# A change to a kernel

A Trainium2 kernel in raw Bass. Each change is traced through the code before it is run; then its result is given, and at the end why.

## The inputs

From the reference program:

~~~python
D_MODEL = 1024
BATCH = 1
SEQ = 512
DEPTH = 1
SSM_GROUP = 16
SSM_WIDTH = D_MODEL // 2
SSM_GROUPS = SSM_WIDTH // SSM_GROUP
SSM_STATE = 64
CONV_WIDTH = D_MODEL
CONV_K = 3
D_FF = 4 * D_MODEL
NORM_EPS = 1e-6
DT_MIN = 1e-3
DT_MAX = 1e-1
SPLIT_SIZES = (SSM_WIDTH, CONV_WIDTH, CONV_WIDTH, CONV_WIDTH, D_MODEL, D_MODEL)
IN_COLS = sum(SPLIT_SIZES)
SPLIT_POINTS = tuple(int(v) for v in np.cumsum(SPLIT_SIZES)[:-1])
CTX_LEN = 256
GRID_W = 64
MIX_W = D_MODEL
F_W = MIX_W // 2
F_GROUPS = 4
F_GROUP_W = F_W // F_GROUPS
DN_W = MIX_W - F_W
DN_HEADS = 4
DK = DN_W // DN_HEADS
DV = DN_W // DN_HEADS
QK_W = DN_HEADS * DK
V_W = DN_HEADS * DV
CONV_CH = 2 * QK_W + V_W
W_IN = F_W + CONV_CH + V_W + 4 * DN_HEADS
CHUNK = 64
N_GROUPS = 4
EXPERTS_PER_GROUP = 8
N_EXPERTS = N_GROUPS * EXPERTS_PER_GROUP
TOP_K = 2
D_EXPERT = D_MODEL // 2
MOE_BLOCK = 128
EPS = 1e-6
_drawn_inputs = setup_inputs
def setup_inputs(seed=0):
    out = dict(first_inputs(seed))
    for name, value in second_inputs(seed + 1).items():
        if name != "x":
            out[name + "_2"] = value
    return out
def setup_inputs(seed=0):
    import zlib
    import numpy as np
    out = dict(_drawn_inputs(seed))
    spreads = {}
    factors = {'lam_re': 64.0,
     'lam_im': 30.208,
     'log_dt': 28.752,
     'ssm_b_re': 39.779,
     'ssm_b_im': 31.544,
     'ssm_c_re': 38.712,
     'ssm_c_im': 40.552,
     'conv_b': 4.546,
     'norm_mlp_g': 2.725,
     'ctx_2': 5.347,
     'c_ctx_2': 8.0,
     'b_mod_2': 4.131,
     'norm1_g_2': 7.313,
     'onorm_g_2': 8.0,
     'norm2_g_2': 4.418,
     'b_group_2': 8.0,
     'b_router_2': 25.938,
     'final_g_2': 8.456}
    for name, (base, spread) in spreads.items():
        noise = np.random.default_rng([zlib.crc32(name.encode()), seed]).standard_normal(out[name].shape)
        drawn = base * np.exp(spread * noise) if base else spread * noise
        out[name] = __import__('jax').numpy.asarray(drawn.astype(out[name].dtype))
    for name, factor in factors.items():
        out[name] = (out[name] * factor).astype(out[name].dtype)
    return out
~~~

## The kernel

This version passes the check below. Parts that the changes do not touch are left out, as marked.

~~~python
from contextlib import ExitStack
import concourse.bass as bass
import numpy as np
from concourse import mybir
F32 = mybir.dt.float32
I32 = mybir.dt.int32
ALU = mybir.AluOpType
ACT = mybir.ActivationFunctionType
AXX = mybir.AxisListType.X
P = 128
D = 1024
T = 512
TC = 256
KD = D // P
KT = T // P
EPS = 1e-6
# ... lines 17 to 19 left out
NJ = 16
F_FF = 4096
H = 4
NE = 32
# ... lines 24 to 33 left out
BLOCKS = [(q, b, RANK_ROWS[r]) for q, r in enumerate(RANK_AT) for b in range(RANK_BLOCKS[r])]
# ... lines 35 to 41 left out
NBO = min(n for n, b in enumerate(BLOCKS) if b[0] == QO)
W_SLOT = (32, 16, 80, 96, 128, 48, 0, 112)
# ... lines 44 to 50 stand in the diff
CO = {}
_n = 0
for _name, _w in (("ident", P), ("ones", P), ("up", P), ("lo", P), ("up_s", P), ("bdu", P), ("bdl", P),
# ... lines 54 to 77 left out
def dense_plan():
    units = []
    def unit(name, groups):
        units.append((name, groups))
# ... lines 82 to 95 left out
    unit("wo0", "DDDD")
    unit("wo1", "DDDD")
    unit("-n2", "AD" * 4)
# ... lines 99 to 109 stand in the diff
            if (h, q) == (1, 2):
                unit("-mc", "D")
                unit("-mb", "D" * 8)
# ... lines 113 to 123 left out
    unit("-gs", "DD")
    unit("-ot", "DDDD")
    unit("wp0", "")
# ... lines 127 to 132 stand in the diff
        (0, 3): (("kk", 3),), (0, 4): (("kq", 3),), (0, 5): (("ktok", 0),), (0, 6): (("vtok", 0), ("ktok", 3)),
        (0, 7): (("vtok", 3), ("ktok", 1)), (0, 8): (("vtok", 1), ("ktok", 2), ("vtok", 2)),
# ... lines 135 to 226 left out
class Count:
    def __init__(self, sem):
        self.sem, self.n = sem, 0
    def done(self, eng, ins):
        self.n += 1
        ins.then_inc(self.sem, 1)
        eng.wait_ge(self.sem, self.n)
def program(nc, a, out):
    units = dense_plan()
    names = [u for u, _ in units if u[0] != "-"]
    first_group, total = {}, 0
# ... lines 238 to 240 left out
        first_group[name] = total
# ... lines 242 to 245 left out
    last_group = {n: first_group[n] + len(ev) for n, ev in units}
# ... lines 247 to 252 left out
    with ExitStack() as ctx:
# ... lines 254 to 256 left out
        def sem(name):
            if name not in sems:
                sems[name] = ctx.enter_context(nc.semaphore(name))
            return sems[name]
        K1 = 256
# ... lines 262 to 268 stand in the diff
        VT = at(104, 8).rearrange("p (c t) -> p c t", c=4)
        CT = at(112, 8).rearrange("p (c t) -> p c t", c=4)
        YB = at(120, 16).rearrange("p (c t) -> p c t", c=KD)
        GC = at(136, 16).rearrange("p (c t) -> p c t", c=KD)
        xn = at(120, 16).rearrange("p (k d) -> p k d", k=KT)
        H1 = at(104, 32).rearrange("p (c t) -> p c t", c=16)
# ... lines 275 to 286 left out
        n2g = at(92, 4)
        modb = at(168, 16)
        ctr = at(80, 8).rearrange("p (k d) -> p k d", k=2)
        xn3 = at(136, 16).rearrange("p (k d) -> p k d", k=KT)
        hcT = at(96, 8).rearrange("p (c t) -> p c t", c=KD)
# ... lines 292 to 313 left out
        R_ = [at(144 + 2 * s, 2) for s in range(2)]
# ... lines 315 to 319 left out
        rawc = at(190, 3)[:, 0:516].rearrange("p (b x) -> p b x", b=2)
# ... lines 321 to 328 left out
        S = at(164, 4).rearrange("p (d h e) -> p d h e", d=2, h=H)
# ... lines 330 to 337 left out
        YO = [at(160 + 2 * s, 2) for s in range(2)]
# ... lines 339 to 347 left out
        YP = at(168, 4).rearrange("p (h n) -> p h n", h=2)
# ... lines 349 to 364 left out
        st = sb("st", [P, 8, 8])
        mc = sb("mc", [P, 4, 8])
# ... lines 367 to 375 left out
        wr = rowsf[:, 0:KD * 36].rearrange("p (k n) -> p k n", k=KD)
        rb = rowsf[:, KD * 36:KD * 36 + 36]
        flat = sm[:].rearrange("p a b -> p (a b)")
# ... lines 379 to 381 left out
        gfb = at(184, 4)
        PB = [ctx.enter_context(nc.psum_tensor(f"pb{n}", [P, 512], F32)) for n in range(8)]
        col = lambda t, n: c1[:, t, n:n + 1]
        b_in_col = lambda n: col(0, n)
        conv_w_col = lambda k, c: col(0, 44 + 8 * k + c)
# ... lines 387 to 398 stand in the diff
                return k8, cols(w_in, 0)
# ... lines 400 to 404 left out
            if name[:2] == "wo":
                return k8, cols(a["w_out"][0], 512 * h)
            if name in ("ga", "gb"):
                return k4, a["w_glu_" + name[1]][0].rearrange("(k p) n -> p k n", p=P)
# ... lines 409 to 417 stand in the diff
                return slot[:, 0:3 * T].rearrange("p (k n) -> p k n", k=3), a["dft_t"].rearrange("(k p) n -> p k n", p=P)
            if name[:2] == "wp":
                return k8, cols(a["w_out_2"][0], 512 * h)
            if name[:3] == "mod":
                return k8, cols(a["w_mod_2"][0], 512 * int(name[3:]))
            raise KeyError(name)
        W = {n: unit_view(n)[0] for n in names}
# ... lines 425 to 439 stand in the diff
        def unit_evacuated(eng, name):
            evacuated(eng, last_group[name] - 1)
        def act_loads(act):
# ... lines 443 to 452 left out
            row_loads.append((ldt[:], a["log_dt"][0].rearrange("(j g) -> j g", g=2)))
# ... lines 454 to 461 stand in the diff
                nc.scalar.activation(junk, src[:, k], ACT.Square, accum_out=st[:, 0, k:k + 1]).then_inc(
                    sem("squares"), 1)
                act.wait_ge(sem("squares"), SQUARES[tag] + k + 1)
        def dve_rstd(dve, chain, nk, width, tag, row=0):
            dve.wait_ge(sem("squares"), SQUARES[tag] + nk)
            chain.done(dve, nc.vector.tensor_scalar(st[:, 1, 0:nk], st[:, 0, 0:nk], 1.0 / width, EPS, ALU.mult, ALU.add))
            nc.vector.tensor_copy(st[:, 2, 0:nk], st[:, 1, 0:nk]).then_inc(sem("means"), 1)
            dve.wait_ge(sem("roots"), NORM[tag] + 1)
            chain.done(dve, nc.vector.reciprocal(st[:, 4, 0:nk], st[:, 3, 0:nk]))
        def act_root(act, nk, tag):
            act.wait_ge(sem("means"), NORM[tag] + 1)
            nc.scalar.activation(st[:, 3, 0:nk], st[:, 2, 0:nk], ACT.Sqrt).then_inc(sem("roots"), 1)
        def dve_scale_rows(dve, src, dst, nk, tag):
            for k in range(nk):
                nc.vector.tensor_scalar(dst[:, k], src[:, k], st[:, 4, k:k + 1], None, ALU.mult).then_inc(
                    sem("rows_scaled"), 1)
        def pe_turn(pe, src, nk, tag, first=0):
# ... lines 479 to 484 left out
                l.then_inc(sem("group_done"), 1)
        def act_turned(act, dst, nk, tag, scale, bias=None, first=0):
            for c in range(KD):
                g = first_group["-" + tag] + first + c
                act.wait_ge(sem("group_done"), g + 1)
                nc.scalar.activation(dst[:, c, 0:nk * P], PB[g % 4][:, 0:nk * P], ACT.Identity, scale=scale(c),
                                     bias=bias(c) if bias else 0.0).then_inc(sem("act_evac"), 1)
# ... lines 492 to 497 left out
            l.then_inc(sem("group_done"), 1)
        def pe_unit_T(pe, name, src, kn, cols=range(4), width=T):
            g0 = first_group[name]
            for i, m in enumerate(cols):
                pe_group(pe, g0 + i, PB[(g0 + i) % 4][:, 0:width], [W[name][:, k, m * P:(m + 1) * P] for k in range(kn)],
                         [src[:, k, 0:width] for k in range(kn)])
        def pe_unit_R(pe, name, src, kn, width=512):
            g0 = first_group[name]
            for k in range(KT):
                pe_group(pe, g0 + k, PB[(g0 + k) % 4][:, 0:width], [src[:, c, k * P:(k + 1) * P] for c in range(kn)],
                         [W[name][:, c, 0:width] for c in range(kn)])
        BETA, G, GCUM, EG, NEG, KDEC, ETOT = range(7)
# ... lines 510 to 513 left out
        def pe_mod(pe):
            pe.wait_ge(sem("mod_unit_used"), 12)
            g = first_group["-mc"]
            evacuated(pe, g - 4)
            for i in range(32):
                o = 128 * i if i < 16 else 6144 + 128 * (i - 16)
                l = nc.tensor.matmul(PB[g % 4][:, i:i + 1], modacc[:, o:o + P], ones[:, 0:1], start=True, stop=True)
            l.then_inc(sem("group_done"), 1)
            g = first_group["-mb"]
            for i in range(8):
                pe_group(pe, g + i, PB[(g + i) % 4][:], [ones], [modacc[:, 2048 + 512 * i:2560 + 512 * i]])
            pe.wait_ge(sem("rows_nc"), 2)
            pe_turn(pe, ctr, 2, "nc")
            unit_evacuated(pe, "-nc")
        def dve_mod(dve, ch, do, bank):
            STT, TT = nc.vector.scalar_tensor_tensor, nc.vector.tensor_tensor
            g = first_group["-mc"]
            ps = bank(g)
            mcf = mc[:].rearrange("p a b -> p (a b)")
            for i in range(2):
                ins = TT(mcf[:, 16 * i:16 * i + 16], ps[:, 16 * i:16 * i + 16], c1[:, 2, 16:32], ALU.add)
                if i:
                    ins.then_inc(sem("dve_evac"), 1)
                    evacuated(dve, g)
                else:
                    do(ins)
            for i in (1, 3):
                STT(mc[:, i], mc[:, i], 1.0, c1[:, 1, 116:124], ALU.add, ALU.mult).then_inc(sem("mc_ready"), 1)
            g = first_group["-mb"]
            dve.wait_ge(sem("bmod_loaded"), 32)
            for i in range(8):
                ps = bank(g + i)
                v = modb[:, 512 * i:512 * i + 512]
                TT(v, ps[:], v, ALU.add).then_inc(sem("dve_evac"), 1)
            evacuated(dve, g + 7)
            do(STT(modb[:, 2048:3072], modb[:, 2048:3072], 1.0, n2g, ALU.add, ALU.mult))
        by_eight = lambda x: x.rearrange("p (q c) -> p c q", c=KD)
        wp_bank = lambda k, h: PB[4 + k + 2 * h] if k < 2 else PB[WPG[k][h] % 4]
        def pe_second(pe):
# ... lines 553 to 568 left out
            l.then_inc(sem("group_done"), 1)
            for name in ("ik", "iv", "iq", "iz", "if"):
                loaded(pe, name)
                g0 = first_group[name]
                for i in range(last_group[name] - g0):
                    src, w = (xT, T) if i < 4 else (hcT, TC)
# ... lines 575 to 593 left out
                l.then_inc(sem("group_done"), 1)
# ... lines 595 to 598 left out
            l.then_inc(sem("group_done"), 1)
# ... lines 600 to 611 left out
                l.then_inc(sem("group_done"), 1)
# ... lines 613 to 619 left out
            l.then_inc(sem("group_done"), 1)
# ... lines 621 to 634 left out
            pe.wait_ge(sem("wr_loaded"), 64)
# ... lines 636 to 643 left out
                l.then_inc(sem("group_done"), 1)
# ... lines 645 to 649 left out
                    mixed_half(k, h, 4 if k < 2 else 0, 8).then_inc(sem("group_done"), 1)
# ... lines 651 to 657 left out
                    l.then_inc(sem("group_done"), 1)
# ... lines 659 to 674 left out
            nc.tensor.matmul(PB[g % 4][:, P:2 * P], ones, both, start=True, stop=True).then_inc(sem("group_done"), 1)
# ... lines 676 to 681 left out
        S_PE = [u for u in N_PE if u[0] in ("kk", "kq", "ktok", "vtok", "ks", "qs", "v", "su", "o")]
# ... lines 683 to 867 left out
                act.wait_ge(sem("group_done"), g + 1)
                act.wait_ge(sem("raw_zero"), 2 if i < 4 else 1)
# ... lines 870 to 875 left out
                nc.scalar.activation(dst, src, ACT.Copy).then_inc(sem("act_evac"), 1)
# ... lines 877 to 883 left out
                act.wait_ge(sem("group_done"), g + i + 1)
                nc.scalar.activation(gT[0:16, o:o + w], PB[(g + i) % 4][0:16, 0:w], ACT.Copy).then_inc(sem("act_evac"), 1)
# ... lines 886 to 905 left out
                act.wait_ge(sem("group_done"), g + 1)
# ... lines 907 to 914 left out
                act.wait_ge(sem("group_done"), g + 1)
# ... lines 916 to 922 left out
                act.wait_ge(sem("group_done"), g + 1)
                dst, src = (fy[:, i // 2, i % 2], PB[g % 4][:]) if i < 4 else (f_mid[0:1], PB[g % 4][0:1])
                nc.scalar.activation(dst, src, ACT.Copy).then_inc(sem("act_evac"), 1)
            for q in range(4):
                g = first_group["dft"] + q
                act.wait_ge(sem("group_done"), g + 1)
# ... lines 929 to 1034 left out
            V.tensor_copy(st[:, 6, 0:KT], st[:, 1, 0:KT]).then_inc(sem("means"), 1)
# ... lines 1036 to 1039 left out
            dve.wait_ge(sem("roots"), NORM["x1"] + 1)
# ... lines 1041 to 1043 left out
            V.memset(raw.rearrange("p b y x -> p (b y x)"), 0.0).then_inc(sem("raw_zero"), 1)
# ... lines 1045 to 1051 left out
                        ins.then_inc(sem("dve_evac"), 1)
# ... lines 1053 to 1094 left out
                STT(zT[:, c], tbuf[:, c % 2], 1.0, bank(g)[:], ALU.add, ALU.mult).then_inc(sem("dve_evac"), 1)
# ... lines 1096 to 1100 left out
                TT(fT[:, c, HALF + 1:T], ps[:, 1:HALF], fold[:, c, HALF - 1:0:-1], ALU.subtract).then_inc(sem("dve_evac"), 1)
# ... lines 1102 to 1105 left out
                TT(mixF[:, q, T - 1:HALF:-1], ps[:, 1:HALF], fold[:, q, 1:HALF], ALU.subtract).then_inc(sem("dve_evac"), 1)
# ... lines 1107 to 1114 left out
            V.tensor_copy(gsc, bank(g)[:, 0:16]).then_inc(sem("dve_evac"), 1)
# ... lines 1116 to 1120 left out
            TT(rb, bank(g + 1)[:, 0:36], rb, ALU.add).then_inc(sem("dve_evac"), 1)
# ... lines 1122 to 1125 left out
                STT(zT[:, h], bank(g)[:], col(1, 124), zT[:, h], ALU.mult, ALU.mult).then_inc(sem("dve_evac"), 1)
# ... lines 1127 to 1130 left out
                V.tensor_copy(lg[:, k], bank(LGG[k])[:, 0:36]).then_inc(sem("dve_evac"), 1)
# ... lines 1132 to 1136 left out
                    dve.wait_ge(sem("group_done"), g + 1)
                    TT(t, wp_bank(k, h)[:], modb[:, c], ALU.mult).then_inc(sem("dve_evac"), 1)
# ... lines 1139 to 1143 left out
            dve.wait_ge(sem("squares"), SQUARES["n5"] + KT)
            do(TS(st[:, 1, 0:KT], st[:, 0, 0:KT], 1.0 / D, EPS, ALU.mult, ALU.add))
            V.tensor_copy(st[:, 2, 0:KT], st[:, 1, 0:KT]).then_inc(sem("means"), 1)
            raw_logits(2)
            dve.wait_ge(sem("roots"), NORM["n5"] + 1)
# ... lines 1149 to 1307 left out
            sp.wait_ge(sem("group_done"), last_group["wp1"])
# ... lines 1309 to 1320 left out
                sp.dma_start(ldt[0:1, :], a["b_group_2"][:, 0:2]).then_inc(sem("ov_end"), 16)
# ... lines 1322 to 1367 left out
                        pool.wait_ge(sem("group_done"), last_group["if"])
# ... lines 1369 to 1625 left out
        def dve_experts(dve, do, between, first_only=False):
# ... lines 1627 to 1632 left out
            def gained(s, step, parts=2):
                x = XG[s].rearrange("p c n -> p (c n)")
                if parts == 4:
                    step(TT(view4(x), view4(PB[s][:]), quarters(8), ALU.mult))
                    return TT(view4(x), view4(x), quarters(0), ALU.add)
                x = view(x)
                step(TT(x, view(PB[s][:]), cols(8), ALU.mult))
                return TT(x, x, cols(0), ALU.add)
# ... lines 1641 to 1680 left out
                    def done(ins):
                        ins.then_inc(sem("ov_dve"), 1)
                        dve.wait_ge(sem("ov_dve"), b * 5 + i)
# ... lines 1684 to 1716 left out
                    sem("squares"), 1)
                act.wait_ge(sem("squares"), SQUARES["n5"] + k + 1)
                for i in range(2):
                    g = XTG[k][i]
                    act.wait_ge(sem("group_done"), g + 1)
                    if k >= 2 and i == 0:
                        act.wait_ge(sem("group_done"), LGG[k - 2] + 1)
                    nc.scalar.activation(x2T[k % 2][:, 4 * i:4 * i + 4].rearrange("p c t -> p (c t)"), PB[g % 4][:], ACT.Copy).then_inc(
                        sem("act_evac"), 1)
# ... lines 1726 to 1737 left out
            nc.scalar.activation(st[:, 6, 0:1], st[:, 7, 0:1], ACT.Sqrt).then_inc(sem("roots"), 1)
            act.wait_ge(sem("roots"), NORM["n6"] + 1)
# ... lines 1740 to 1742 left out
                    sem("squares"), 1)
                act.wait_ge(sem("squares"), SQUARES["n6"] + k + 1)
                nc.scalar.activation(st[:, 3, k:k + 1], st[:, 0, k:k + 1], ACT.Sqrt, scale=1.0 / D,
                                     bias=st[:, 7, 0:1]).then_inc(sem("roots"), 1)
# ... lines 1747 to 1778 left out
            V.tensor_copy(at(160, 8)[:, P * 11:P * 13], bank(g)[:, 0:2 * P]).then_inc(sem("dve_evac"), 1)
# ... lines 1780 to 1907 left out
            def between(n):
                if n in prepare:
                    prepare[n]()
                for j in ADD_AT.get(n, ()):
                    add_rows(j)
# ... lines 1913 to 1919 left out
                dve.wait_ge(sem("roots"), NORM["n6"] + k + 2)
# ... lines 1921 to 1931 left out
        def _(sp):
# ... lines 1933 to 1945 left out
        def _(pe):
# ... lines 1947 to 1995 left out
            for j, (name, m) in enumerate(SSM_PAIRS):
# ... lines 1997 to 2001 left out
                src = YB if name == "co0" else xT
# ... lines 2003 to 2029 left out
            for name in ("wo0", "wo1"):
                loaded(pe, name)
                pe_unit_R(pe, name, GC, KD)
            unit_evacuated(pe, "wo1")
# ... lines 2034 to 2051 stand in the diff
            act_loads(act)
            act.wait_ge(sem("x_loaded"), 16)
            act_squares(act, res, KT, at(136, 4), "n1")
            act_root(act, KT, "n1")
            act.wait_ge(sem("cols_turned"), 2)
            for t, n in enumerate((120, 125, 32)):
                nc.scalar.activation(c1[:, t, 0:n], PB[7][:, t * P:t * P + n], ACT.Copy).then_inc(sem("cols_ready"), 1)
            nc.scalar.activation(sm[:, 0], PB[7][:, 384:384 + NJ], ACT.Copy).then_inc(sem("ldt_col"), 1)
            act.wait_ge(sem("cols_ready"), 3)
            act_turned(act, xT, KT, "n1", lambda c: col(0, 76 + c))
            def group(g, dst, func=ACT.Identity, scale=1.0, bias=0.0):
                act.wait_ge(sem("group_done"), g + 1)
                nc.scalar.activation(dst, PB[g % 4][:], func, scale=scale, bias=bias).then_inc(sem("act_evac"), 1)
# ... lines 2065 to 2108 left out
            g0 = first_group["-n2"]
            for c in range(0, KD, 2):
# ... lines 2111 to 2131 stand in the diff
            act.dma_start(wr[:, :, 0:4], wr_src("w_group_2")).then_inc(sem("wr_loaded"), 16)
            act.dma_start(wr[:, :, 4:36], wr_src("w_router_2")).then_inc(sem("wr_loaded"), 16)
# ... lines 2134 to 2141 stand in the diff
                for n, src in enumerate((res, xn3)):
# ... lines 2143 to 2156 stand in the diff
        @block.vector
        def _(dve):
            V = nc.vector
            ch = Count(sem("dve_step"))
            TT, TS, STT = V.tensor_tensor, V.tensor_scalar, V.scalar_tensor_tensor
# ... lines 2162 to 2242 left out
            for r in range(2):
                for g in range(2):
                    rg = slice(64 * g, 64 * g + 64)
                    src = PB[4 + r][rg, :].rearrange("p (j g c) -> p j g c", j=NJ, g=2)[:, :, g]
# ... lines 2247 to 2295 left out
            def bank(g):
                dve.wait_ge(sem("group_done"), g + 1)
                return PB[g % 4]
            def conv(h, c):
                g = first_group[f"cv{h}"] + c
                ps = bank(g)
                evacuated(dve, first_group[f"cg{h}"] + c)
                STT(VT[:, c], ps[:], b_in_col(20 + 4 * h + c), VT[:, c], ALU.add, ALU.mult).then_inc(sem("dve_evac"), 1)
# ... lines 2304 to 2308 left out
            def conv_gate(h, c):
                g = first_group[f"bg{h}"] + c
                ps = bank(g)
                dve.wait_ge(sem("conv_done"), 4 * h + c + 1)
                STT(YB[:, 4 * h + c], ps[:], b_in_col(4 + 4 * h + c), CT[:, c], ALU.add, ALU.mult).then_inc(sem("dve_evac"), 1)
            def merge_conv(h, c):
                g = first_group[f"co{h}"] + c
                ps = bank(g)
                evacuated(dve, first_group[f"gc{h}"] + c)
                STT(GC[:, 4 * h + c], GC[:, 4 * h + c], 1.0, ps[:], ALU.add, ALU.mult).then_inc(sem("dve_evac"), 1)
# ... lines 2319 to 2334 left out
            for c in range(KD):
                ps = bank(g0 + 2 * c)
                evacuated(dve, g0 + 2 * c + 1)
                evacuated(dve, first_group[f"gs{c // 4}"] + c % 4)
                STT(at(112, 2), at(104 + 2 * (c % 2), 2), 1.0, ps[:], ALU.add, ALU.mult).then_inc(sem("dve_evac"), 1)
# ... lines 2340 to 2345 left out
            for h in range(2):
                for k in range(KT):
                    ps = bank(first_group[f"wo{h}"] + k)
                    v = res[:, k, 512 * h:512 * h + 512]
                    STT(v, ps[:], 0.125, v, ALU.mult, ALU.add).then_inc(sem("dve_evac"), 1)
# ... lines 2351 to 2353 left out
            do(TS(sc[:, 0], sc[:, 0], 0.5, None, ALU.mult))
# ... lines 2355 to 2360 stand in the diff
            def n3_rows(lo, hi, tag):
                dve.wait_ge(sem("squares"), SQUARES["n3"] + 2 * hi)
                do(TS(st[:, 1, lo:hi], st[:, 0, lo:hi], 1.0 / D, EPS, ALU.mult, ALU.add))
                do(TS(st[:, 6, lo:hi], st[:, 1, lo:hi], EPS, None, ALU.mult))
                STT(st[:, 2, lo:hi], st[:, 5, lo:hi], 1.0 / D, st[:, 6, lo:hi], ALU.mult, ALU.add).then_inc(sem("means"), 1)
                dve.wait_ge(sem("roots"), NORM[tag] + 1)
# ... lines 2367 to 2377 stand in the diff
                        if k == 0:
                            ins = TS(acc, W[name][:, k], s_col, None, ALU.mult)
                        else:
                            ins = STT(acc, W[name][:, k], s_col, acc, ALU.mult, ALU.add)
                        if k == KD - 1 and s == jobs[-1][0]:
                            ins.then_inc(sem("mod_unit_used"), 1)
                            dve.wait_ge(sem("mod_unit_used"), m + 1)
                        else:
# ... lines 2386 to 2419 stand in the diff
            TT = nc.gpsimd.tensor_tensor
            for r, w in enumerate(("ssm_b_re", "ssm_b_im")):
# ... lines 2422 to 2429 left out
            pc = Count(sem("pool_step"))
            for j in range(NJ):
                hi = lambda r: tab_h[:, r, j].unsqueeze(2).to_broadcast([P, 16, 32])
                lo = lambda r: tab_l[:, r, j].unsqueeze(1).to_broadcast([P, 16, 32])
# ... lines 2434 to 2437 left out
                for r, (x, y, op) in enumerate(((0, 1, ALU.subtract), (1, 0, ALU.add))):
                    pc.n += 1
                    TT(v(t0), hi(x), lo(0), ALU.mult).then_inc(pc.sem, 1)
                    pc.done(pool, TT(v(t1), hi(y), lo(1), ALU.mult))
                    ins = TT(rot[:, j % 2, r], t0, t1, op)
                    if r:
                        ins.then_inc(sem("rot_ready"), 1)
# ... lines 2445 to 2450 stand in the diff
        'ssm_c_im', 'ssm_d', 'w_glu_a', 'w_glu_b', 'conv_w', 'conv_b', 'w_conv_out', 'w_out', 'norm_mlp_g', 'w_ff1',
        'w_ff2', 'norm_final_g', 'c_2', 'ctx_2', 'c_ctx_2', 'w_mod_2', 'b_mod_2', 'norm1_g_2', 'w_in_2', 'conv_w_2',
# ... lines 2453 to 2470 left out
~~~

## The check

Each version is built for the chip and then run in the instruction-level simulator with its race detector on. The run must end, and the outputs must be finite and agree with the reference within bounds. A version can fail by a data race, a semaphore race, a deadlock, NaN or inf, wrong values, a read of memory that it has not written, or a refusal by the build. The simulator fills memory that was never written with NaN and refuses most reads of bytes that still belong to an earlier tile. The race detector takes semaphore waits and drains, with what follows from them, as order. Queue order serves between TensorE's matmuls and transposes, except in the row-tile case below; on another engine it does not order a compute instruction's write after an earlier compute instruction's read, whatever the distance. It also counts as data races, when nothing orders them, two engines on one PSUM bank and 32-partition quadrant, reads included; two matmuls from different row tiles of one tiling mode into one bank and quadrant; and two Pool instructions in which different Q7 cores both read or both write the same 16 partitions, the cores being counted from each operand's start partition. A wait on an engine's compute instruction covers its earlier compute instructions. Most reads of SBUF or PSUM bytes last written under another tensor's name are refused, padding included.

## Change 1, to the kernel above

~~~diff
--- before.py
+++ after.py
@@ -44,7 +44,8 @@
 EROWS = 576
 XROWS = EROWS * NE
 ZROWS = XROWS // 6
-RSLOTS = 4
+RSLOTS = 3
+FIXED_SLOT = {"wp0": 3, "wp1": 4}
 UNIT = 4096
 MAGIC = 12582912.0
 TWO_PI = 6.2831850051879883
@@ -99,11 +100,11 @@
     m = 0
     for h in range(2):
         for q in range(4):
-            unit(f"f1_{h}{q}", "AAAA")
+            unit(f"f1_{h}{q}", "")
             unit(f"mod{m}", "")
             m += 1
         for q in range(4):
-            unit(f"f2_{h}{q}", "DDDD")
+            unit(f"f2_{h}{q}", "")
             if m < 12:
                 unit(f"mod{m}", "")
                 m += 1
@@ -127,6 +128,15 @@
     unit("wp1", "DDDD" + "AAD" + "DD" + "AAD" + "DD" + "AAD" + "AAD")
     unit("-cn", "D")
     return units
+SEVEN = [f"f{f}_{h}{q}" for h in range(2) for f in (1, 2) for q in range(4)]
+VISITS = ("M1", "M2", "M6", "M5", "M3", "M7", "M4")
+def visit(name, m):
+    return 7 * SEVEN.index(name) + VISITS.index(m)
+SEVEN_DVE = {"f1": 7, "f2": 11}
+LAST_READ = {"f1": {"M2": 1, "M6": 2, "M5": 3, "M3": 4, "M7": 6, "M4": 7},
+             "f2": {"M2": 2, "M6": 3, "M5": 6, "M3": 7, "M7": 8, "M4": 11}}
+def seven_dve(name, step):
+    return sum(SEVEN_DVE[n[:2]] for n in SEVEN[:SEVEN.index(name)]) + step
 CHUNKS = ((4, 5, 0, 1, 2, 3), (5, 4, 3, 2, 1, 0))
 NPAIR = 6
 FILL = {(0, 0): (("ktok", 4), ("vtok", 4)), (0, 1): (("ktok", 5), ("vtok", 5)), (0, 2): (("kk", 0), ("kq", 0)),
@@ -262,7 +272,12 @@
         arena = sb("arena", [P, 193 * K1])
         def at(kib, kib_n):
             return arena[:, int(kib * K1):int((kib + kib_n) * K1)]
-        ring = [at(16 * s, 16) for s in range(RSLOTS)]
+        ring = [at(16 * s, 16) for s in range(RSLOTS)] + [at(48, 16), at(0, 16)]
+        quarter_of = lambda o: at(o, 4).rearrange("p (j c) -> p j c", j=4)
+        WS = [quarter_of(o) for o in (48, 52, 56)]
+        XS = [quarter_of(o) for o in (60, 96, 100)]
+        HS = {(0, 0): [quarter_of(o) for o in (168, 172, 176)], (0, 1): [quarter_of(o) for o in (180, 184, 188)],
+              (1, 0): [quarter_of(o) for o in (168, 172, 176)], (1, 1): [quarter_of(o) for o in (60, 188, 88)]}
         res = at(64, 16).rearrange("p (k d) -> p k d", k=KT)
         xT = at(80, 16).rearrange("p (c t) -> p c t", c=KD)
         U = at(96, 8).rearrange("p (c t) -> p c t", c=4)
@@ -387,12 +402,13 @@
         conv_b_col = lambda c: col(0, 68 + c)
         SSM_PAIRS = [(name, m) for name in ("cv0", "bg0", "cg1", "cv1", "bg1", "gc0", "gc1", "co0") for m in (0, 2)]
         block = ctx.enter_context(nc.Block())
+        def slot_of(name):
+            return FIXED_SLOT[name] if name in FIXED_SLOT else names.index(name) % RSLOTS
         def unit_view(name):
-            slot = ring[names.index(name) % RSLOTS]
+            slot = ring[slot_of(name)]
             cols = lambda w, c0, n=512: w[:, c0:c0 + n].rearrange("(k p) n -> p k n", p=P)
             k8 = slot.rearrange("p (k n) -> p k n", k=8)
             k4 = slot.rearrange("p (k n) -> p k n", k=4)
-            k16 = slot.rearrange("p (k n) -> p k n", k=16)
             h = int(name[-1]) if name[-1].isdigit() else 0
             w_in = a["w_in"][0]
             if name == "u":
@@ -409,9 +425,9 @@
             if name[:2] == "f1":
                 return k8, cols(a["w_ff1"][0], 2048 * int(name[3]) + 512 * int(name[4]))
             if name[:2] == "f2":
-                return k16, a["w_ff2"][0][2048 * int(name[3]):2048 * int(name[3]) + 2048,
-                                          256 * int(name[4]):256 * int(name[4]) + 256].rearrange(
-                                              "(k p) n -> p k n", p=P)
+                f0 = 2048 * int(name[3]) + 1024 * (int(name[4]) // 2)
+                return k8, a["w_ff2"][0][f0:f0 + 1024, 512 * (int(name[4]) % 2):512 * (int(name[4]) % 2) + 512].rearrange(
+                    "(k p) n -> p k n", p=P)
             if name in ("ik", "iv", "iq", "iz", "if"):
                 return k8, cols(a["w_in_2"][0], {"f": 0, "q": 512, "k": 1024, "v": 1536, "z": 2048}[name[1]])
             if name == "dft":
@@ -425,15 +441,24 @@
         mod_units = [n for n in names if n[:3] == "mod"]
         def load_unit(eng, name):
             dst, src = unit_view(name)
-            eng.dma_start(dst, src).then_inc(sem(f"unit_loaded{names.index(name) % RSLOTS}"), 16)
+            eng.dma_start(dst, src).then_inc(sem(f"unit_loaded{slot_of(name)}"), 16)
         def loaded(eng, name):
-            n = names.index(name)
-            eng.wait_ge(sem(f"unit_loaded{n % RSLOTS}"), 16 * (n // RSLOTS + 1))
+            n = 0 if name in FIXED_SLOT else names.index(name) // RSLOTS
+            eng.wait_ge(sem(f"unit_loaded{slot_of(name)}"), 16 * (n + 1))
         def freed(eng, name):
             if name in mod_units:
                 eng.wait_ge(sem("mod_unit_used"), mod_units.index(name) + 1)
+            elif name in SEVEN:
+                visited(eng, name, "M4")
             else:
                 eng.wait_ge(sem("group_done"), last_group[name])
+        def visited(eng, name, m):
+            eng.wait_ge(sem("seven_done"), visit(name, m) + 1)
+        def bank_free(eng, name, m):
+            if m == "M1":
+                eng.wait_ge(sem("seven_act"), SEVEN.index(name) + 1)
+            else:
+                eng.wait_ge(sem("seven_dve"), seven_dve(name, LAST_READ[name[:2]][m]))
         def evacuated(eng, g):
             e, n = groups[g]
             eng.wait_ge(sem({"A": "act_evac", "D": "dve_evac"}[e]), n + 1)
@@ -454,8 +479,135 @@
             for dst, src in row_loads:
                 act.dma_start(dst, src).then_inc(sem("rows_loaded"), 16)
         N_ROWS = 15
+        def quarters(x):
+            return {"11": x[:, 0:4, 0:256], "12": x[:, 0:4, 256:512], "21": x[:, 4:8, 0:256], "22": x[:, 4:8, 256:512]}
+        def left(x):
+            q = quarters(x)
+            return {"11": q["11"], "12": q["21"], "21": q["12"], "22": q["22"]}
+        def left_sums(tt, x, s, after):
+            l = left(x)
+            after(0, tt(s[0], l["21"], l["22"], ALU.add))
+            after(1, tt(s[1], s[0], l["11"], ALU.subtract))
+            after(2, tt(l["21"], l["11"], l["21"], ALU.subtract))
+            after(3, tt(s[2], l["12"], s[1], ALU.subtract))
+        def right_sums(tt, x, t, after):
+            r = quarters(x)
+            after(0, tt(t[0], r["12"], r["11"], ALU.subtract))
+            after(1, tt(t[1], r["22"], t[0], ALU.subtract))
+            after(2, tt(r["12"], r["22"], r["12"], ALU.subtract))
+            after(3, tt(t[2], r["21"], t[1], ALU.subtract))
+        def factors(m, x, s, y, t):
+            l, r = left(x), quarters(y)
+            return {"M1": (l["11"], r["11"]), "M2": (l["12"], r["21"]), "M3": (s[2], r["22"]), "M4": (l["22"], t[2]),
+                    "M5": (s[0], t[0]), "M6": (s[1], t[1]), "M7": (l["21"], r["12"])}[m]
+        def seven_bank(name, m):
+            return PB[4 + visit(name, m) % 4]
+        def seven_operands(name):
+            h, q = int(name[3]), int(name[4])
+            if name[:2] == "f1":
+                return W[name], WS, xT, XS
+            return H1[:, 8 * (q // 2):8 * (q // 2) + 8], HS[h, q // 2], W[name], WS
+        def pe_seven(pe, name):
+            n = SEVEN.index(name)
+            loaded(pe, name)
+            for m in VISITS:
+                if visit(name, m) >= 4:
+                    before = visit(name, m) - 4
+                    bank_free(pe, SEVEN[before // 7], VISITS[before % 7])
+                if name[:2] == "f1":
+                    step = {"M5": 1, "M6": 2, "M7": 3, "M3": 4}.get(m)
+                    if m in ("M5", "M6", "M7", "M4"):
+                        pe.wait_ge(sem("x_sums"), {"M5": 1, "M6": 2, "M7": 3, "M4": 4}[m])
+                else:
+                    if m == "M1":
+                        pe.wait_ge(sem("h_ready"), 16 * int(name[3]) + 8 * (int(name[4]) // 2) + 8)
+                    step = {"M5": 1, "M6": 2, "M7": 3, "M4": 4}.get(m)
+                    if m in ("M5", "M6", "M7", "M3"):
+                        pe.wait_ge(sem("h_sums"), 8 * int(name[3]) + 4 * (int(name[4]) // 2) + {"M5": 1, "M6": 2, "M7": 3, "M3": 4}[m])
+                if step:
+                    pe.wait_ge(sem("w_sums"), 4 * n + step)
+                l, r = factors(m, *seven_operands(name))
+                bank = seven_bank(name, m)
+                for p in range(2):
+                    for j in range(4):
+                        ins = nc.tensor.matmul(bank[:, 256 * p:256 * p + 256], l[:, j, P * p:P * p + P], r[:, j],
+                                               start=(j == 0), stop=(j == 3))
+                ins.then_inc(sem("seven_done"), 1)
+        def pool_seven(pool):
+            TT = nc.gpsimd.tensor_tensor
+            for n, name in enumerate(SEVEN):
+                h, q = int(name[3]), int(name[4])
+                def weight_sum(i, ins):
+                    ins.then_inc(sem("w_sums"), 1)
+                    pool.wait_ge(sem("w_sums"), 4 * n + i + 1)
+                    if n and i == 0:
+                        visited(pool, SEVEN[n - 1], "M6")
+                    if n and i == 2:
+                        visited(pool, SEVEN[n - 1], "M3" if SEVEN[n - 1][:2] == "f1" else "M4")
+                def hidden_sum(i, ins):
+                    ins.then_inc(sem("h_sums"), 1)
+                    pool.wait_ge(sem("h_sums"), 8 * h + 4 * (q % 2) + i + 1)
+                if name[:2] == "f2" and q < 2:
+                    pool.wait_ge(sem("h_ready"), 16 * h + 8 * q + 8)
+                    left_sums(TT, H1[:, 8 * q:8 * q + 8], HS[h, q], hidden_sum)
+                loaded(pool, name)
+                if n:
+                    visited(pool, SEVEN[n - 1], "M5")
+                (left_sums if name[:2] == "f1" else right_sums)(TT, W[name], WS, weight_sum)
+        def hidden_quarter(name, c):
+            f0 = 4 * int(name[4])
+            return H1[:, f0 + 2 * (c[0] == "2"):f0 + 2 * (c[0] == "2") + 2, 256 * (c[1] == "2"):256 * (c[1] == "2") + 256]
+        in_two = lambda bank: bank[:].rearrange("p (a b) -> p a b", a=2)
+        sum_f2 = flat[:, 0:512]
+        def act_second_product(act, name):
+            before = SEVEN[SEVEN.index(name) - 1]
+            if before[:2] == "f2":
+                act.wait_ge(sem("seven_dve"), seven_dve(before, 10))
+            visited(act, name, "M1")
+            nc.scalar.activation(sum_f2, seven_bank(name, "M1")[:], ACT.Copy).then_inc(sem("seven_act"), 1)
+        def act_first(act, name, relu):
+            visited(act, name, "M1")
+            nc.scalar.activation(hidden_quarter(name, "21"), in_two(seven_bank(name, "M1")), ACT.Copy).then_inc(sem("seven_act"), 1)
+            for c, m in (("11", "M2"), ("12", "M3"), ("22", "M7"), ("21", "M4")):
+                x = hidden_quarter(name, c)
+                bank_free(act, name, m)
+                relu.done(act, nc.scalar.activation(x, x, ACT.Relu))
+                nc.scalar.activation(x, x, ACT.Square).then_inc(sem("h_ready"), 1)
+        def dve_first(dve, name, between):
+            c11, c12, c21, c22 = (hidden_quarter(name, c) for c in ("11", "12", "21", "22"))
+            bank_free(dve, name, "M1")
+            for step, (m, dst, x, rows_of_mod) in enumerate((
+                    ("M2", c11, c21, 2), ("M6", c21, c21, 0), ("M5", c22, c21, 1), ("M3", c12, c22, 2), ("M7", c21, c21, 0),
+                    ("M7", c22, c22, 1), ("M4", c21, c21, 2))):
+                visited(dve, name, m)
+                nc.vector.tensor_tensor(dst, x, in_two(seven_bank(name, m)), ALU.add).then_inc(sem("seven_dve"), 1)
+                dve.wait_ge(sem("seven_dve"), seven_dve(name, step + 1))
+                between(rows_of_mod)
+        def dve_second_product(dve, name, between, last):
+            d0 = 512 * (int(name[4]) % 2)
+            def into_res(c, src):
+                for p in range(2):
+                    k = p + 2 * (c[0] == "2")
+                    v = res[:, k, d0 + 256 * (c[1] == "2"):d0 + 256 * (c[1] == "2") + 256]
+                    ins = nc.vector.scalar_tensor_tensor(v, src[:, 256 * p:256 * p + 256], r_sq[:, k:k + 1], v, ALU.mult, ALU.add)
+                return ins
+            bank_free(dve, name, "M1")
+            for step, (c, m, rows_of_mod) in enumerate((
+                    ("11", None, 0), ("11", "M2", 2), (None, "M6", 0), ("12", None, 0), ("22", "M5", 0), ("12", "M5", 1),
+                    ("12", "M3", 2), (None, "M7", 0), ("21", None, 0), ("22", None, 0), ("21", "M4", 3))):
+                if m:
+                    visited(dve, name, m)
+                if c:
+                    ins = into_res(c, seven_bank(name, m) if m else sum_f2)
+                else:
+                    ins = nc.vector.tensor_tensor(sum_f2, sum_f2, seven_bank(name, m)[:], ALU.add)
+                ins.then_inc(sem("seven_dve"), 1)
+                dve.wait_ge(sem("seven_dve"), seven_dve(name, step + 1))
+                between(rows_of_mod)
+                if last and m:
+                    last(m)
         SQUARES = {"n1": 0, "n2": 4, "nc": 8, "n3": 10, "n5": 18, "n6": 22}
-        NORM = {tag: i for i, tag in enumerate(("n1", "nc", "n3", "n3b", "x1", "n5", "n6"))}
+        NORM = {tag: i for i, tag in enumerate(("n1", "nc", "n3", "x1", "n5", "n6"))}
         r_sq = st[:, 2, 4:8]
         def act_squares(act, src, nk, junk, tag):
             for k in range(nk):
@@ -2034,18 +2186,10 @@
             pe_turn(pe, res, KT, "n2")
             evacuated(pe, last_group["-n2"] - 2)
             unit_evacuated(pe, "-n2")
-            for h in range(2):
-                for q in range(4):
-                    loaded(pe, f"f1_{h}{q}")
-                    if h == 1 and q == 0:
-                        pass
-                    pe_unit_T(pe, f"f1_{h}{q}", xT, KD)
-                unit_evacuated(pe, f"f1_{h}3")
-                for q in range(4):
-                    loaded(pe, f"f2_{h}{q}")
-                    if (h, q) == (1, 3):
-                        pe_mod(pe)
-                    pe_unit_R(pe, f"f2_{h}{q}", H1, 16, 256)
+            for name in SEVEN:
+                if name == "f2_13":
+                    pe_mod(pe)
+                pe_seven(pe, name)
             pe_second(pe)
         @block.scalar
         def _(act):
@@ -2111,21 +2255,22 @@
                 act.wait_ge(sem("group_done"), g0 + c + 1)
                 nc.scalar.activation(xT[:, c], PB[(g0 + c) % 4][:], ACT.Copy, scale=col(1, c)).then_inc(sem("act_evac"), 1)
             act_squares(act, res, KT, at(152, 4), "n2")
-            act.dma_start(gfb, a["norm_final_g"].rearrange("(o d) -> o d", o=1).to_broadcast([P, D])).then_inc(
-                sem("gfb_loaded"), 16)
-            act.dma_start(modb, a["b_mod_2"][:, 2048:6144].to_broadcast([P, 4096])).then_inc(sem("bmod_loaded"), 16)
             act.dma_start(wg, a["w_in_2"][0][:, 2560:2576].rearrange("(k p) n -> p k n", p=P)).then_inc(sem("wg_loaded"), 16)
             act.dma_start(gkb[:, 0], a["dt_bias_2"].rearrange("o d h -> o (d h)").to_broadcast([P, 8])).then_inc(
                 sem("wg_loaded"), 16)
             act.dma_start(gkb[:, 1], a["a_log_2"].rearrange("o d h -> o (d h)").to_broadcast([P, 8])).then_inc(
                 sem("wg_loaded"), 16)
             relu = Count(sem("relu_done"))
-            for h in range(2):
-                for c in range(16):
-                    g = first_group[f"f1_{h}{c // 4}"] + c % 4
-                    act.wait_ge(sem("group_done"), g + 1)
-                    relu.done(act, nc.scalar.activation(at(188 + 2 * (c % 2), 2), PB[g % 4][:], ACT.Relu))
-                    nc.scalar.activation(H1[:, c], at(188 + 2 * (c % 2), 2), ACT.Square).then_inc(sem("act_evac"), 1)
+            for name in SEVEN:
+                if name == "f1_10":
+                    visited(act, "f2_03", "M4")
+                    act.dma_start(gfb, a["norm_final_g"].rearrange("(o d) -> o d", o=1).to_broadcast([P, D])).then_inc(
+                        sem("gfb_loaded"), 16)
+                if name[:2] == "f1":
+                    act_first(act, name, relu)
+                else:
+                    act_second_product(act, name)
+            visited(act, "f1_13", "M4")
             act.dma_start(ctr, a["ctx_2"][0].rearrange("(k p) d -> p k d", p=P)).then_inc(sem("ctx_loaded"), 16)
             act.dma_start(n2g, a["norm2_g_2"].to_broadcast([P, D])).then_inc(sem("bmod_loaded"), 16)
             wr_src = lambda w: a[w][0].rearrange("(p k) n -> p k n", p=P)
@@ -2134,8 +2279,10 @@
             act.dma_start(rb[:, 0:4], a["b_group_2"].to_broadcast([P, 4])).then_inc(sem("wr_loaded"), 16)
             act.dma_start(rb[:, 4:36], a["b_router_2"].to_broadcast([P, NE])).then_inc(sem("wr_loaded"), 16)
             act.wait_ge(sem("ctx_loaded"), 16)
-            act_squares(act, ctr, 2, at(88, 4), "nc")
+            act_squares(act, ctr, 2, at(100, 4), "nc")
             act_root(act, 2, "nc")
+            visited(act, "f2_11", "M4")
+            act.dma_start(modb, a["b_mod_2"][:, 2048:6144].to_broadcast([P, 4096])).then_inc(sem("bmod_loaded"), 16)
             act.wait_ge(sem("mc_ready"), 2)
             act_turned(act, hcT, 2, "nc", lambda c: mc[:, 3, c:c + 1], lambda c: mc[:, 2, c:c + 1])
             for k in range(KT):
@@ -2143,14 +2290,11 @@
                     if n:
                         act.wait_ge(sem("gained_ready"), k + 1)
                     else:
-                        evacuated(act, first_group["f2_13"] + k)
-                    nc.scalar.activation(at(88, 4), src[:, k], ACT.Square, accum_out=st[:, (0, 5)[n], k:k + 1]).then_inc(
+                        bank_free(act, "f2_13", "M3" if k < 2 else "M4")
+                    nc.scalar.activation(at(104, 4), src[:, k], ACT.Square, accum_out=st[:, (0, 5)[n], k:k + 1]).then_inc(
                         sem("squares"), 1)
                     act.wait_ge(sem("squares"), SQUARES["n3"] + 2 * k + n + 1)
-                if k >= 2:
-                    lo = (0, 3)[k - 2]
-                    act.wait_ge(sem("means"), NORM["n3"] + k - 1)
-                    nc.scalar.activation(st[:, 3, lo:k + 1], st[:, 2, lo:k + 1], ACT.Sqrt).then_inc(sem("roots"), 1)
+            act_root(act, KT, "n3")
             act.wait_ge(sem("means"), NORM["x1"] + 1)
             nc.scalar.activation(st[:, 7, 0:KT], st[:, 1, 0:KT], ACT.Sqrt).then_inc(sem("roots"), 1)
             act_second(act, group)
@@ -2355,6 +2499,12 @@
             g0 = first_group["-n2"]
             for c in range(1, KD, 2):
                 TS(xT[:, c], bank(g0 + c)[:], col(1, c), None, ALU.mult).then_inc(sem("dve_evac"), 1)
+            evacuated(dve, last_group["-n2"] - 2)
+            evacuated(dve, last_group["-n2"] - 1)
+            def moving_sum(i, ins):
+                ins.then_inc(sem("x_sums"), 1)
+                dve.wait_ge(sem("x_sums"), i + 1)
+            right_sums(TT, xT, XS, moving_sum)
             dve.wait_ge(sem("squares"), SQUARES["n2"] + KT)
             do(TS(st[:, 1, 0:KT], st[:, 0, 0:KT], 1.0 / D, EPS, ALU.mult, ALU.add))
             do(V.reciprocal(r_sq, st[:, 1, 0:KT]))
@@ -2367,11 +2517,15 @@
                 do(V.reciprocal(st[:, 4, lo:hi], st[:, 3, lo:hi]))
                 for k in range(lo, hi):
                     TS(xn3[:, k], xn3[:, k], st[:, 4, k:k + 1], None, ALU.mult).then_inc(sem("rows_scaled"), 1)
-            def mod(m):
-                name = f"mod{m}"
-                loaded(dve, name)
-                jobs = [(0, 512 * m)] + ([(8, 6144 + 512 * m)] if m < 4 else [])
-                for k in range(KD):
+            mod_rows = Count(None)
+            def mod(n):
+                for _ in range(n):
+                    m, k = divmod(mod_rows.n, KD)
+                    mod_rows.n += 1
+                    name = f"mod{m}"
+                    if k == 0:
+                        loaded(dve, name)
+                    jobs = [(0, 512 * m)] + ([(8, 6144 + 512 * m)] if m < 4 else [])
                     for s, o in jobs:
                         acc = modacc[:, o:o + 512]
                         s_col = sc[:, 0, s + k:s + k + 1]
@@ -2386,34 +2540,29 @@
                             ch.n += 1
                             ins.then_inc(ch.sem, 1)
                     dve.wait_ge(ch.sem, ch.n)
-            for name in names[names.index("f1_00"):]:
-                if name[:3] == "mod":
-                    mod(int(name[3:]))
-                if name[:2] == "f2":
-                    q = int(name[4])
-                    for k in range(KT):
-                        g = first_group[name] + k
-                        ps = bank(g)
-                        v = res[:, k, 256 * q:256 * q + 256]
-                        STT(v, ps[:, 0:256], r_sq[:, k:k + 1], v, ALU.mult, ALU.add).then_inc(sem("dve_evac"), 1)
-                        if name == "f2_13":
-                            evacuated(dve, g)
-                            TT(xn3[:, k], res[:, k], gfb, ALU.mult).then_inc(sem("gained_ready"), 1)
-                        if name == "f2_13" and k == 2:
-                            n3_rows(0, 3, "n3")
-                    if name == "f2_11":
-                        dve.wait_ge(sem("squares"), SQUARES["nc"] + 2)
-                        do(TS(st[:, 1, 0:2], st[:, 0, 0:2], 1.0 / D, EPS, ALU.mult, ALU.add))
-                        V.tensor_copy(st[:, 2, 0:2], st[:, 1, 0:2]).then_inc(sem("means"), 1)
-                        dve.wait_ge(sem("roots"), NORM["nc"] + 1)
-                        do(V.reciprocal(st[:, 4, 0:2], st[:, 3, 0:2]))
-                        for k in range(2):
-                            TS(ctr[:, k], ctr[:, k], st[:, 4, k:k + 1], None, ALU.mult).then_inc(sem("rows_nc"), 1)
-                    if name == "f2_12":
-                        dve.wait_ge(sem("gfb_loaded"), 16)
-                        dve_mod(dve, ch, do, bank)
-                        V.memset(rawc.rearrange("p b x -> p (b x)"), 0.0).then_inc(sem("raw_zero"), 1)
-            n3_rows(3, KT, "n3b")
+            def gained(m):
+                if m == "M6":
+                    V.memset(rawc.rearrange("p b x -> p (b x)"), 0.0).then_inc(sem("raw_zero"), 1)
+                for k in {"M3": (0, 1), "M4": (2, 3)}.get(m, ()):
+                    TT(xn3[:, k], res[:, k], gfb, ALU.mult).then_inc(sem("gained_ready"), 1)
+            for name in SEVEN:
+                between = mod if SEVEN.index(name) < 12 else lambda n: None
+                if name[:2] == "f1":
+                    dve_first(dve, name, between)
+                else:
+                    dve_second_product(dve, name, between, gained if name == "f2_13" else None)
+                if name == "f2_11":
+                    dve.wait_ge(sem("squares"), SQUARES["nc"] + 2)
+                    do(TS(st[:, 1, 0:2], st[:, 0, 0:2], 1.0 / D, EPS, ALU.mult, ALU.add))
+                    V.tensor_copy(st[:, 2, 0:2], st[:, 1, 0:2]).then_inc(sem("means"), 1)
+                    dve.wait_ge(sem("roots"), NORM["nc"] + 1)
+                    do(V.reciprocal(st[:, 4, 0:2], st[:, 3, 0:2]))
+                    for k in range(2):
+                        TS(ctr[:, k], ctr[:, k], st[:, 4, k:k + 1], None, ALU.mult).then_inc(sem("rows_nc"), 1)
+                if name == "f2_12":
+                    dve.wait_ge(sem("gfb_loaded"), 16)
+                    dve_mod(dve, ch, do, bank)
+            n3_rows(0, KT, "n3")
             dve_second(dve, ch, do, bank)
         @block.gpsimd
         def _(pool):
@@ -2445,6 +2594,7 @@
                         pool.wait_ge(sem("rot_ready"), j + 1)
                     else:
                         pc.done(pool, ins)
+            pool_seven(pool)
             pool_delta(pool, pc)
             pool_experts(pool)
 _INS = ['x', 'norm_mix_g', 'w_in', 'b_in', 'lam_re', 'lam_im', 'log_dt', 'ssm_b_re', 'ssm_b_im', 'ssm_c_re',
~~~

### Trace

**Step 1. The hunks in order.**
- `RSLOTS` 4 to 3, `FIXED_SLOT` added; ring slots 3 and 4 become `at(48, 16)` and `at(0, 16)`.
- `f1_*` and `f2_*` lose their groups; they get seven products each, counted by `seven_done`, `seven_act`, `seven_dve`.
- New arena views: `WS` 48/52/56, `XS` 60/96/100, `HS` 168 to 192, and 60/188/88.
- `slot_of`, `loaded`, `freed`, the `f2` weight view and the helpers `visited`, `bank_free`.
- Seven-product helpers for PE, Pool, ACT and DVE, with products in banks `PB[4..7]`; `NORM` loses "n3b".
- PE loop over `SEVEN`, with `pe_mod` before `f2_13`.
- ACT: loads of `gfb`, `modb` move; a loop over `SEVEN`; then `ctr`, "nc" squares and root; junk moves to 100 and 104.
- DVE: moving sums, `mod(n)` by rows, loop over `SEVEN` with "nc" work after `f2_11`.
- Pool: `pool_seven` before `pool_delta`.

**Step 2. Is the seven-product algebra right?** The sums are s0=A21+A22, s1=s0-A11, the slot of A21 becomes A11-A21, s2=A12-s1. On the right, t0=B12-B11, t1=B22-t0, B12 becomes B22-B12, t2=B21-t1. The M4 term is therefore negated, and `("M4", c21, c21, 2)` adds it. For `f1`: c11=M1+M2, c21=M1+M6, c22=c21+M5, c12=c22+M3, c21+=M7, c22+=M7, c21+=M4. These are the four quarters. `f2` adds sum_f2 into `res` in the same pattern: 11 gets M1+M2; 12 gets M1+M6+M5+M3; 22 gets M1+M6, M5 and M7; 21 gets M1+M6+M7+M4. No value error here.

**Step 3. Do Pool's sums overwrite what PE still reads?** Before writing s0 for unit n, Pool waits for `visited(pool, SEVEN[n - 1], "M5")`, the reader of s0; after step 0 it waits for M6, before s1; after step 2 for M3 (f1) or M4 (f2), before s2. Each reader is covered. PE's M1 and M2 do not use the quarter that Pool rewrites in place, and M7 waits for step 3.

**Step 4. PSUM banks.** Visit v uses `PB[4 + v % 4]` and waits on the last reader of v-4. For `f1_00`, visit 4 (M3) waits `seven_act` 1; visit 5 (M7) waits `seven_dve` 1, after M2's read; visit 6 (M4) waits 2, after M6. For `f2`, `LAST_READ` matches the eleven steps (M5's last read is step 6, M7's is 8). The bank × quadrant collision named by the Trainium skill's page "PSUM — Partial Sum Buffer" does not arise, since each product has one reading engine, which waits for its write, and the bank's next write waits for the last read.

**Step 5. Aliases.** `gfb` (184 to 188) overlaps `HS[0,1]`; its load follows `visited(act, "f2_03", "M4")`. `modb` (168 to 184) overlaps `HS[1,0]`; it follows `f2_11` M4. `HS[1,1]` at 60 and 88 overlaps `XS[0]` and `xT`; Pool writes it after `h_ready` 32, which needs `f1_13` M4. `rawc` at 190 lies over `HS[1,1][1]`, read by M6; the memset runs at M6 of `f2_13`, after `visited`. `H1` for h=1 is rewritten after the ACT wait on `f2_03` M4. The SP load loop is left out, so the order of `wp0` and `wp1` loads rests on unprinted lines.

**Step 6. mod rows.** `f1` passes 2+0+1+2+0+1+2 = 8 rows, and `f2` passes 2+1+2+3 = 8. Twelve units give 96 rows, so mod 11 ends within `f1_13` and `mod_unit_used` reaches 12. That satisfies `pe.wait_ge(sem("mod_unit_used"), 12)`.

**Step 7. Can the "nc" work be reached?** DVE, directly after finishing `f2_11`, runs

`dve.wait_ge(sem("squares"), SQUARES["nc"] + 2)`

that is, `squares` ≥ 10. The tags give n1 values 1 to 4, n2 values 5 to 8, and nc values 9 and 10. Only `act_squares(act, ctr, 2, at(100, 4), "nc")` supplies the last two. Where does ACT issue it? It stands after `visited(act, "f1_13", "M4")` and the `ctr` load, and these are at the indentation of `for name in SEVEN:`, so after the whole loop. That loop has sixteen units and ends with `f2_12` and `f2_13`.

ACT must therefore pass `act_second_product(act, "f2_12")` and then `act_second_product(act, "f2_13")` first.
- `f2_12`: `before` is `f2_11`, so ACT waits `seven_dve` at step 10 of `f2_11`. DVE has reached it. PE does M1 of `f2_12`, and ACT copies it and increments `seven_act`.
- `f2_13`: `before` is `f2_12`, so ACT waits `seven_dve(f2_12, 10)`. DVE has not begun `f2_12`: it is held at `squares` ≥ 10.

ACT waits for DVE's `f2_12` step 10, and DVE waits for ACT's "nc" squares. This is a cycle.

**Step 8. Can another engine break it?** PE in `f2_12` runs M1, M2, M6, M5 and then M3, whose bank wait is `seven_act`. Its M7 needs bank M2 of `f2_12`, hence `seven_dve` at step 2, so PE stops too. A second cycle exists independently: PE calls `pe_mod` before `f2_13`, which waits `rows_nc` 2, while ACT's `f2_13` wait for M1 comes before the squares that lead to `rows_nc`. Pool increments neither `squares` nor `seven_dve`. The printed ACT lines between the loop and the squares add no early increment, and a stray one in a left-out line would shift every later `SQUARES` base.

Old ACT only produced the `f1` hidden rows in its loop and then loaded `ctr`, so its "nc" squares came without any wait for `f2_10` to `f2_13`. The new loop adds those waits ahead of them.

**Step 9. Smaller points.** `Count(None)` is used only for its `n`. Pool's operands are all SBUF, and DVE takes one PSUM input per instruction. The removed "n3b" wait goes with its single root for all four rows: `NORM["n3"]` is 2 and "x1" 3, in step with the increments.

**Step 10. Weighing.** The printed accesses checked before `f2_12` are ordered. The ACT and DVE cycle holds on every schedule, since each queue issues in order and both waits stand in the printed code. The forecast is that the run stops with ACT waiting on `seven_dve` and DVE waiting on `squares`, before any output is finished.

Verdict before the run: it deadlocks (chance of passing: 3 in 100).

### Result

The version deadlocked.

~~~text
DeadlockException: Deadlock detected!
simulate(): machine quiescent with 13 timeline(s) still parked — deadlock:
  Core 0: DVE waits for ACT, ACT waits for DVE.
  The program has branches, so an instruction said to be still to come may never run.
  Core 0: DVE is stuck at I-9985 (TensorScalarPtr, kernel.py:2556): squares (Sem192) is 8 and must be >= 10. ACT I-7491 (Activation, kernel.py:614) would add 1, but comes 8 instructions after I-7481, where ACT is stuck; 17 more instructions would add to it.
  Core 0: ACT is stuck at I-7481 (EventSemaphore, just before kernel.py:567): seven_dve (Sem157) is 122 and must be >= 132. DVE I-9995 (TensorScalarPtr, kernel.py:592) would add 1, but comes 6 instructions after I-9985, w
~~~

## Trying a fix

Steps 7 and 8 name the cycles. 56 + 66 = 122 counts DVE through `f2_11`; 132 is `seven_dve(f2_12, 10)`. `squares` 8 lacks both "nc" squares. ACT's `f2_13` copy must follow its "nc" squares and, for `pe_mod`, its "nc" turns. The message's tail is cut.

~~~diff
--- before.py
+++ after.py
@@ -2262,5 +2262,5 @@
                 sem("wg_loaded"), 16)
             relu = Count(sem("relu_done"))
-            for name in SEVEN:
+            for name in SEVEN[:-1]:
                 if name == "f1_10":
                     visited(act, "f2_03", "M4")
@@ -2286,4 +2286,5 @@
             act.wait_ge(sem("mc_ready"), 2)
             act_turned(act, hcT, 2, "nc", lambda c: mc[:, 3, c:c + 1], lambda c: mc[:, 2, c:c + 1])
+            act_second_product(act, "f2_13")
             for k in range(KT):
                 for n, src in enumerate((res, xn3)):
~~~

ACT copies `f2_12`, then squares `ctr`, so DVE passes `squares` 10, finishes `f2_12` and enters `dve_mod`. `mc_ready` and `rows_nc` let the turns finish, PE leaves `pe_mod`, and ACT copies `f2_13`. No count changes, and the earlier loads keep their `visited` waits. The risk lies behind the old stop: the unprinted SP loop and the unprinted SP loads of `wp0` and `wp1`, and Pool's later use of the arena, have not yet run. Chance of passing: 72 in 100.

The patched version passed the check.

The run confirms that the patch cures the deadlock; it was not run on a chip. The two lines passed together; neither was tried alone. Moving the `f2_13` copy adds no order that PE lacked: `pe_mod` ends with `unit_evacuated(pe, "-nc")` before that unit's products. Nothing of the change is given up. The forecast's "have not yet run" is too wide for the SP loop, which had loaded earlier units.

## Why change 1 failed

The rule comes from the code and the message: a wait whose increment lies behind a wait for something that the waiter issues only later never ends. Before the change ACT's loop ended with its waits for `f1_13`: through the running count of `group_done` it waited behind `f2_00` to `f2_03`, but on no later `f2` unit, which protected the lines after it. A chip would hang too (not run): the Trainium skill's page "Debugging Trainium Hangs" names unsatisfiable semaphore waits as a cause.

The trace in hindsight. Step 7 decided it, naming both waits and the cycle.

Step 8 holds in "Its M7 needs bank M2 of `f2_12`": `f2_12` has index 14, so its M1 is visit 98 and its M7 is visit 103, and four earlier is visit 99, M2. Its second cycle, through `rows_nc`, is supported by the code. The run stopped before `pe_mod`, and the patched version removes that cycle as well, since the copy of `f2_13` now follows the "nc" turns.

Step 5 left the SP loads of `wp0` and `wp1` open on unprinted lines; the patched version, which keeps those lines, shows no checker fault there.

To carry over. When a wait is put ahead of an engine's increments, in a loop or not, check that what the new wait needs does not lie, directly or through a third engine, behind a wait for those increments.
